# A change to a kernel

A Trainium2 kernel in raw Bass for eight cores. Each change is traced through the code before it is run; then its result is given, and at the end why.

## The inputs

From the reference program:

~~~python
D_MODEL = 1024
BATCH = 1
SEQ = 1024
DEPTH = 1
HG_HEADS = 4
HG_DK = 128
HG_DV = 128
HG_W = HG_HEADS * HG_DK
HG_VW = HG_HEADS * HG_DV
HG_CHUNK = 64
SB_HEADS = 8
SB_DH = 64
SB_W = SB_HEADS * SB_DH
DA_HEADS = 4
DA_DH = 64
DA_DV = 2 * DA_DH
DA_QK = DA_HEADS * 2 * DA_DH
DA_W = DA_HEADS * DA_DV
REL_BUCKETS = 32
REL_MAX_DIST = 128
D_FF = 2816
CONV_W = 3
Q_BLOCK = 128
N_BRANCH = 3
RMS_EPS = 1e-6
IN_SPLITS = (HG_W, HG_W, HG_VW, HG_VW,
             SB_W, SB_W, SB_W,
             DA_QK, DA_QK, DA_W,
             N_BRANCH * D_MODEL)
IN_WIDTH = sum(IN_SPLITS)
kernel_name = 'hybrid_hgrn2_stickbreak_diffattn_block'
_drawn_inputs = setup_inputs
def setup_inputs(seed: int = 0) -> dict:
    key = jax.random.key(seed)
    ks = jax.random.split(key, 18)
    def nrm(k, shape, scale):
        return jax.random.normal(k, shape, jnp.float32) * scale
    ff2 = 2 * D_FF
    return {
        'x': nrm(ks[0], (BATCH, SEQ, D_MODEL), 1.0),
        'attn_norm_w': 1.0 + nrm(ks[1], (DEPTH, D_MODEL), 0.05),
        'w_in': nrm(ks[2], (DEPTH, D_MODEL, IN_WIDTH), D_MODEL ** -0.5),
        'hgrn_lower_bounds': nrm(ks[3], (DEPTH, HG_W), 0.5),
        'hgrn_onorm_w': 1.0 + nrm(ks[4], (DEPTH, HG_DV), 0.05),
        'w_hgrn_out': nrm(ks[5], (DEPTH, HG_VW, D_MODEL), HG_VW ** -0.5),
        'w_sb_out': nrm(ks[6], (DEPTH, SB_W, D_MODEL), SB_W ** -0.5),
        'diff_lambda': nrm(ks[7], (DEPTH, 4, DA_DH), 0.1),
        'diff_onorm_w': 1.0 + nrm(ks[8], (DEPTH, DA_DV), 0.05),
        'w_diff_out': nrm(ks[9], (DEPTH, DA_W, D_MODEL), DA_W ** -0.5),
        'rel_bias': nrm(ks[10], (REL_BUCKETS, DA_HEADS), 0.5),
        'w_out': nrm(ks[11], (DEPTH, D_MODEL, D_MODEL), D_MODEL ** -0.5),
        'ffn_norm_w': 1.0 + nrm(ks[12], (DEPTH, D_MODEL), 0.05),
        'w_up': nrm(ks[13], (DEPTH, D_MODEL, ff2), D_MODEL ** -0.5),
        'conv_w': nrm(ks[14], (DEPTH, CONV_W, ff2), CONV_W ** -0.5),
        'conv_b': nrm(ks[15], (DEPTH, ff2), 0.01),
        'w_down': nrm(ks[16], (DEPTH, D_FF, D_MODEL), D_FF ** -0.5),
        'final_norm_w': 1.0 + nrm(ks[17], (D_MODEL,), 0.05),
    }
def setup_inputs(seed=0):
    import zlib
    import numpy as np
    out = dict(_drawn_inputs(seed))
    spreads = {}
    factors = {'hgrn_onorm_w': 3.697, 'conv_b': 8.0, 'diff_onorm_w': 3.813, 'ffn_norm_w': 3.15}
    for name, (base, spread) in spreads.items():
        noise = np.random.default_rng([zlib.crc32(name.encode()), seed]).standard_normal(out[name].shape)
        drawn = base * np.exp(spread * noise) if base else spread * noise
        out[name] = __import__('jax').numpy.asarray(drawn.astype(out[name].dtype))
    for name, factor in factors.items():
        out[name] = (out[name] * factor).astype(out[name].dtype)
    return out
~~~

## The kernel

This version passes the check below. Parts that the changes do not touch are left out, as marked.

~~~python
from contextlib import ExitStack
import math
import numpy as np
import concourse.bass as bass
from concourse import mybir
F32 = mybir.dt.float32
F32R = mybir.dt.float32r
I32 = mybir.dt.int32
ALU = mybir.AluOpType
ACT = mybir.ActivationFunctionType
AX = mybir.AxisListType
CORES = 8
P = 128
S = 1024
D = 1024
KT = D // P
HALF = 512
NT = S // P
HALO = 2
NQ = P + HALO
OWN = slice(HALO, NQ)
HEADS = 4
DH = 64
BT = 512 // P
LEVELS = 7
STEPS = LEVELS + 1
FT = 2816 // P
DOWN_LAG = 3
EPS = 1e-6
NEG = -1e30
CAUSAL = 3 * NEG
EXP_CAP = 40.0
QK_SCALE = DH ** -0.5
HG_SCALE = P ** -0.5
LAM_INIT = 0.8 - 0.6 * math.exp(0.0)
BUCKETS, MAX_DIST = 32, 128
EXP_LN = "natural_log_exp_and_others"
CHUNK = P
CHUNKS = S // CHUNK
X_SLOTS = 5
PARTIAL = 2
ROWS_AT = 6
OWN_FIRST, OWN_BETWEEN = 3, 4
X_SLOT = (0, 1, 2, 3, 4, 1, 0, 2)
NORMS = (1, 2, 3, 0, 4, 5, 6, 7)
PAST = S - P
ASC = S + 1
DESC = 2 * P - 1
ROW = ASC + DESC
HG, SB, DA = range(3)
W_IN = {"hq": 0, "hf": 4, "hv": 8, "hg": 12, "sq": 16, "sk": 20, "sv": 24, "dq": 28, "dk": 32, "dv": 36, "gate": 40}
SLOTS, LATE_SLOTS = 4, 3
RAW_SLOTS, W_RAW, K_RAW, V_RAW, A_RAW = 9, 8, 8, 1, 4
BANKS = 4
IN_FLIGHT = 12
DMA_SCRATCH = 1024
def mlp_sequence():
    out = []
    for f in range(FT + DOWN_LAG):
        ups = [("up", (f, 0)), ("up", (f, 1))] if f < FT else []
        downs = [("down", (f - DOWN_LAG,))] if f >= DOWN_LAG else []
        out += downs + ups if f == FT - 1 else ups + downs
    return out
def make_units():
    units = [("in", W_IN["hv"] + i) for i in range(4)]
    units += [("in", W_IN[w] + i) for w in ("hq", "hg", "hf") for i in range(4)]
    units += [("in", W_IN["sv"] + i) for i in range(4)]
    units += [("in", W_IN[w] + i) for i in range(4) for w in ("sq", "sk")]
    units += [("in", W_IN[w] + i) for w in ("dv", "dk", "dq") for i in range(4)]
    units += [("in", W_IN["gate"] + i) for i in range(3 * KT)]
    units += [("branch", b, j) for b in range(3) for j in range(KT // 2)]
    units += [("out", d) for d in range(KT)]
    for kind, args in mlp_sequence():
        units.append(("up", args[0] + FT * args[1]) if kind == "up" else ("down", args[0]))
    return units
UNITS = make_units()
AT = {u: n for n, u in enumerate(UNITS)}
def own_after(q):
    units = [(kind, u) for kind in "QG" for u in range(4)]
    at = q - OWN_FIRST
    return units[at:at + 1] if 0 <= at < OWN_BETWEEN else units[OWN_BETWEEN:] if q == CHUNKS - 1 else []
def rooted(q):
    return (2, 1)[q] if q < 2 else q + 1
def normed(q):
    return NORMS.index(q) + 1
def make_groups():
    groups = []
    add = lambda kind, args, unit, parts=KT: groups.append((kind, args, AT[unit], parts))
    values = lambda b, w: [add("V", (b, g, i), ("in", W_IN[w] + 2 * g)) for g in range(2) for i in range(NT)]
    col = lambda w, u: ("in", W_IN[w] + u)
    for q in range(CHUNKS):
        for half in range(2):
            add("V", (HG, half, q), ("in", W_IN["hv"] + 2 * half), KT if q else 2 * KT)
        for kind, u in own_after(q):
            add(kind, (HG, u), col("hq" if kind == "Q" else "hg", u))
    for u in range(4):
        for h in range(2):
            add("F", (u, h), col("hf", u))
    values(SB, "sv")
    for u in range(4):
        if u == 0:
            add("Q", (SB, u), col("sq", u))
        add("K", (SB, u, 0), col("sk", u))
        if u:
            add("Q", (SB, u), col("sq", u))
        add("K", (SB, u, 1), col("sk", u))
    values(DA, "dv")
    for u in range(4):
        for h in range(2):
            add("K", (DA, u, h), col("dk", u))
    for u in range(4):
        add("Q", (DA, u), col("dq", u))
    for n in range(3 * KT):
        add("gate", (n,), col("gate", n))
    for b in range(3):
        for d in range(KT):
            add("y", (b, d), ("branch", b, d // 2), BT)
    for d in range(KT):
        add("out", (d,), ("out", d))
    for f in range(FT):
        for i in range(2):
            add("up", (f, i), ("up", f + FT * i))
    return groups
GROUPS = make_groups()
GROUP_AT = {(kind, args): g for g, (kind, args, _, _) in enumerate(GROUPS)}
def last_unit(g, part):
    kind, args, unit, parts = GROUPS[g]
    if kind == "V":
        return 2 if args[2] == NT - 1 and part == parts - 1 else 0
    if kind in ("F", "K"):
        return 1 if args[-1] == 1 and part == parts - 1 else 0
    if kind == "y":
        return 1 if args[1] % 2 == 1 and part == parts - 1 else 0
    return 1 if part == parts - 1 else 0
def used_events():
    at = {AT["down", f]: ("down_ps", f + 1) for f in range(FT)}
    for g, (_, _, unit, parts) in enumerate(GROUPS):
        for i in range(last_unit(g, parts - 1)):
            at[unit + i] = ("done", g + 1)
    return at
USED = used_events()
assert len(USED) == len(UNITS)
def is_split(n):
    kind, *args = UNITS[n]
    parts = ("hv", "hf", "sv", "sk", "dv", "dk")
    return kind == "down" or (kind == "in" and any(W_IN[w] <= args[0] < W_IN[w] + 4 for w in parts))
SPLITS = [n for n in range(len(UNITS)) if is_split(n)]
SPLIT_OF = {n: i for i, n in enumerate(SPLITS)}
LATE = SPLIT_OF[AT["down", 0]]
def before(i):
    size, first = (SLOTS, 0) if i < LATE else (LATE_SLOTS, LATE)
    return SPLITS[i - size] if i - size >= first else None
def hi_by(i):
    return "act" if i >= LATE or i < SLOTS else "pool"
def lo_by(i):
    return "dve" if i < SLOTS else "pool"
def count_to(by, engine, i):
    return sum(by(m) == engine for m in range(i + 1))
def is_plain(g):
    return GROUPS[g][0] == "V" and GROUPS[g][1][0] != SB
HI_GROUPS = [g for g, group in enumerate(GROUPS) if group[0] in "VK" and not is_plain(g)]
def make_order():
    order = []
    state = {"split": 0, "used": 0, "part": 0, "hi": 0}
    waiting, consumed = [], set()
    def parts_of(*names, together=1):
        out = []
        for first in range(0, len(names), together):
            block = names[first:first + together]
            counts = [1 if name[0] == "down" else GROUPS[GROUP_AT[name]][3] for name in block]
            for part, name in [(part, name) for part in range(counts[0]) for name in block]:
                down, parts = name[0] == "down", counts[0]
                g = None if down else GROUP_AT[name]
                steps = [("down",) + name[1] if down else ("mm", g, part)]
                state["part"] += KT if down else 1
                unit, count = (AT["down", name[1][0]], 1) if down else (GROUPS[g][2], last_unit(g, part))
                consumed.update(range(unit, unit + count))
                while state["used"] in consumed:
                    state["used"] += 1
                at = state["split"]
                if state["part"] - state["hi"] >= HI_GAP and at < len(SPLITS):
                    if state["used"] > (AT["branch", DA, KT // 2 - 1] if before(at) is None else before(at)):
                        steps.append(("hi", at))
                        waiting.append((state["part"] + (LO_LAG if at >= LATE else 0), at))
                        state["split"] += 1
                        state["hi"] = state["part"]
                while waiting and waiting[0][0] <= state["part"]:
                    steps.append(("lo", waiting.pop(0)[1]))
                if part == parts - 1 and not down:
                    steps.insert(1 if name[0] == "out" else len(steps), ("evac", g))
                out.append(steps)
        return out
    def run(parts, between=()):
        between = list(between)
        for n, steps in enumerate(parts):
            while between and between[0][0] <= n:
                order.append(between.pop(0)[1])
            order.extend(steps)
        order.extend(step for _, step in between)
    state["split"] = SLOTS
    order.extend([("sq", 0), ("xw", 0), ("add", 0), ("hi", 0), ("lo", 0), ("sq", 1), ("add", 1), ("xw", 1), ("hi", 1)])
    leaving = []
    for q in range(CHUNKS):
        blocks = [parts_of(("V", (HG, half, q))) for half in range(2)] + [parts_of((kind, (HG, u))) for kind, u in own_after(q)]
        evacs = [step for parts in blocks for steps in parts for step in steps if step[0] == "evac"]
        blocks = [[[step for step in steps if step[0] != "evac"] for steps in parts] for parts in blocks]
        if q == 0:
            run(blocks[0], [(8, ("column",)), (8, ("sum", 0))] + [(13, step) for step in (
                ("sum", 1), ("root", 1), ("column_root",), ("root", 0), ("y", 1), ("lo", 1), ("norm", 1), ("own", 1), ("hi", 2), ("sq", 2),
                ("lo", 2), ("hi", 3), ("add", 2), ("xw", 2), ("lo", 3), ("sq", 3))])
            run(blocks[1])
        elif q == 1:
            run(blocks[0], [(4, ("sum", 2)), (4, ("root", 2)), (4, ("y", 2)), (4, ("norm", 2))])
            order.extend([("add", 3), ("xw", 3)] + leaving + [("sq", 4)])
            run(blocks[1], [(5, ("sum", 3)), (5, ("root", 3)), (5, ("y", 3)), (5, ("norm", 3)), (5, ("add", 4))])
        else:
            if q + 2 < CHUNKS:
                order.append(("xw", q + 2))
# ... lines 219 to 222 left out
            order.extend(leaving)
            if q + 3 < CHUNKS:
                order.extend([("sq", q + 3), ("add", q + 3)])
            run(blocks[0], [(4, ("rows",))] * (q == ROWS_AT))
            run(blocks[1], [(6, ("sum", q + 2))] * (q + 2 < CHUNKS))
            if q == CHUNKS - 1:
                order.extend(evacs[:2])
                for parts, step in zip(blocks[2:], evacs[2:]):
                    run(parts)
                    order.append(step)
                break
            for parts in blocks[2:]:
                run(parts)
        leaving = evacs
    order.append(("wait_start",))
    order.append(("hg_gate",))
    run(parts_of(("F", (0, 0)), ("F", (0, 1))))
# ... lines 240 to 242 left out
    levels = [(24, ("hg_diag",)), (30, ("hg_prep", 0)), (34, ("hg_diag_mm",)), (38, ("hg_prep", 1))]
# ... lines 244 to 246 left out
            levels.append((46 + 7 * l, ("hg_prep", l + 2)))
    levels += [(92, ("hg_inter",)), (99, ("hg_inter_mm",)), (102, ("hg_intra_mm",)),
               (102, ("fin", HG, 0)), (110, ("fin_mm", HG)), (110, ("fin", HG, 1))]
    run(parts_of(*[("V", (SB, g, i)) for g in range(2) for i in range(NT)]),
        [(3, ("hg_state", 2)), (17, ("hg_halo", 2)), (17, ("hg_turn", 3))] + levels[:1]
        + [(27, ("hg_state", 3))] + levels[1:3] + [(37, ("hg_halo", 3))] + levels[3:])
    order.append(("sb_setup",))
    run(parts_of(("Q", (SB, 0)), ("K", (SB, 0, 0)), ("K", (SB, 0, 1))))
    for u in range(1, 4):
        run(parts_of(("K", (SB, u, 0)), ("Q", (SB, u)), ("K", (SB, u, 1))),
            [(at, ("sb", NT * (u - 1) + j)) for j, at in enumerate((2, 5, 8, 10, 16, 18, 20, 22) if u == 1 else (2, 4, 6, 9, 15, 18, 20, 22))])
    run(parts_of(*[("V", (DA, 0, i)) for i in range(NT)]),
        [(7 + 4 * j, ("sb", NT * 3 + j)) for j in range(NT + SB_TAIL)])
    run(parts_of(*[("V", (DA, 1, i)) for i in range(NT)]))
    run(parts_of(*[("K", (DA, u, h)) for u in range(4) for h in range(2)]))
    order.append(("da_load",))
    run(parts_of(*[("Q", (DA, u)) for u in range(4)]))
# ... lines 264 to 290 left out
HI_GAP = 3
DA_FIRST, DA_REST = 24, 24
LO_LAG = 8
TRI, REST, W_EXP, W_LO, PV = 2, 3, 3, 4, 5
SB_TAIL = PV
SIG_TILES = ((0, 2 * KT), (2 * KT, 3 * KT))
NZ, NE, NS, NW = 5, 2, 3, 3
C_SLOTS = 4
SILU_LAG, A_LAG, A_HI_LAG, A_LO_LAG = 1, 1, 2, 2
MASK_COLS = 5 * P + 4 * NQ
ORDER = make_order()
def make_places():
    step_at = {}
    for at, step in enumerate(ORDER):
        step_at[step] = at
    group_end = {}
    for g, (_, _, unit, parts) in enumerate(GROUPS):
        for i in range(last_unit(g, parts - 1)):
            group_end[unit + i] = step_at["mm", g, parts - 1]
    def released(n):
        if n < SLOTS:
            return max(step_at["lo", n], step_at["mm", GROUP_AT["V", (HG, n // 2, 0)], 2 * KT - 1])
        return step_at["lo", SPLIT_OF[n]] if is_split(n) else group_end[n]
    slot = 0
    free = []
    for count, at in ((RAW_SLOTS, lambda i: 0),
                      (W_RAW, lambda i: group_end[SPLITS[LATE - SLOTS + i // 2]]),
                      (K_RAW, lambda i: step_at["da_logits", HEADS - 1, 1]),
                      (V_RAW, lambda i: step_at["da_pv", HEADS - 1]),
                      (A_RAW, lambda i: step_at["evac", GROUP_AT["y", (DA, KT - 1)]])):
# ... lines 321 to 323 left out
    places, issue, last = [], [], 0
    for n in range(len(UNITS)):
        at, slot = min(free)
        free.remove((at, slot))
        last = max(last, at, step_at["norm", 1] if n == SLOTS else 0)
# ... lines 329 to 332 left out
PLACES, ISSUED_AT = make_places()
def product(eng, out, a_hi, a_lo, b_hi, b_lo, start, stop):
    eng.matmul(out, a_hi, b_hi, start=start, stop=False, skip_group_check=True)
    eng.matmul(out, a_hi, b_lo, start=False, stop=False, skip_group_check=True)
    return eng.matmul(out, a_lo, b_hi, start=False, stop=stop, skip_group_check=True)
def f32(ap):
    return ap.bitcast(F32)
def at_least(eng, sem, value):
    if value > 0:
        eng.wait_ge(sem, value)
class Sems(dict):
    def __init__(self, nc, names):
        super().__init__((name, nc.alloc_semaphore(name)) for name in names.split())
SIGNALS = """
# ... lines 347 to 359 left out
def program(nc, dram, out):
    with ExitStack() as outer:
        sem = Sems(nc, SIGNALS)
        raw_in = [nc.alloc_semaphore(f"raw_in{i}") for i in range(IN_FLIGHT)]
        x_in = [nc.alloc_semaphore(f"x_in{i}") for i in range(X_SLOTS)]
        bias_rows = nc.dram_tensor("bias_rows", [HEADS, ROW], F32).ap()
        def sb(ctx, name, shape, dt=F32):
            return ctx.enter_context(nc.sbuf_tensor(name, shape, dt))
        stay = outer
        with ExitStack() as early:
            W = sb(early, "W", [P, SLOTS, 2, KT, P], F32R)
# ... lines 371 to 384 left out
        column = small[:, 56:57]
# ... lines 386 to 389 left out
        def filler(ctx, name, columns):
            sb(ctx, name, [P, columns])
        region_a, region_b = ExitStack(), ExitStack()
        hT = sb(region_a, "hT", [P, KT, 2, S], F32R)
        with ExitStack() as plain:
            v_plain = sb(plain, "v_plain", [P, NT, 2, 4 * P])
# ... lines 396 to 398 left out
            sq = sb(start, "sq", [P, 2, KT, CHUNK])
# ... lines 400 to 475 left out
        ps = [outer.enter_context(nc.psum_tensor(f"ps{i}", [P, 2 * HALF], F32)) for i in range(4)]
        bank = lambda b: ps[b // 2][:, (b % 2) * HALF:(b % 2 + 1) * HALF]
# ... lines 478 to 481 left out
        g_of = lambda kind, *args: GROUP_AT[kind, args]
# ... lines 483 to 489 left out
        def ring(i, part):
            return W[:, i % SLOTS, part] if i < LATE else W_late[:, (i - LATE) % LATE_SLOTS, part]
        def raw_of(n):
            slot = PLACES[n]
            for tiles, count in ((raw, RAW_SLOTS), (raw_w, W_RAW), (raw_k, K_RAW), (raw_v, V_RAW), (raw_a, A_RAW)):
                if slot < count:
                    return tiles[:, slot]
                slot -= count
        def x_of(q):
            return xr[X_SLOT[q]][:]
        def x_loaded(eng, q):
            eng.wait_ge(x_in[X_SLOT[q]], 16 if q < X_SLOTS else 32)
        def raw_loaded(eng, n):
            eng.wait_ge(raw_in[n % IN_FLIGHT], 16 * (n // IN_FLIGHT + 1))
        def split_wait(eng, i):
            engine = lo_by(i)
            eng.wait_ge(s[f"lo_{engine}"], count_to(lo_by, engine, i))
        def out_wait(eng, g):
            count = sum(is_plain(n) == is_plain(g) for n in range(g + 1))
            eng.wait_ge(s["values_out" if is_plain(g) else "evacuated"], count)
        def used_wait(eng, n):
            signal, count = USED[n]
            eng.wait_ge(s[signal], count)
        def make_hi(eng, i):
            raw_loaded(eng, SPLITS[i])
            if i >= LATE and before(i) is None:
                eng.wait_ge(s["m_sum"], 2 * KT)
            if before(i) is not None:
                used_wait(eng, before(i))
        def hi_wait(eng, i):
            engine = hi_by(i)
            eng.wait_ge(s[f"hi_{engine}"], count_to(hi_by, engine, i))
        def fin_tiles(b):
            if b == HG:
                return hg_o, tmp[:, 0:HEADS], by_head(logf[:, 0:HEADS * NQ])
            return da_o[:], by_head(lg[:, 0, 0:HEADS * NQ]), by_head(lg[:, 1, 0:HEADS * NQ])
        @block.sync
        def _(sp):
            def load_x(q):
                if q >= X_SLOTS:
                    sp.wait_ge(s["hT_lo"], normed(X_SLOT[q]))
                    if X_SLOT[q] < 2:
                        sp.wait_ge(s["own_ok"], 2 if X_SLOT[q] == 1 else 3)
                sp.dma_start(x_of(q), dram["x"][q]).then_inc(x_in[X_SLOT[q]], 16)
# ... lines 534 to 554 left out
            def load_bias(u):
                if u >= 2:
                    sp.wait_ge(s["lg_ok"], 1 + 4 * (u - 1))
                src = bias_rows[u, 2:2 + PAST]
                src = bass.AP(src.tensor, src.offset, [[1, P], [1, PAST]])
                sp.dma_start(bias[:, u % 2, P:S], src).then_inc(s[f"head_in{u % 2}"], 16)
# ... lines 561 to 616 left out
        def _(pool):
            pool.memset(ones[:], 1.0).then_inc(s["ones_ok"], 1)
            def copy(out_ap, in_ap):
                return pool.tensor_scalar(out_ap, in_ap, 1.0, 0.0, ALU.mult, ALU.add)
            def split_hi(n):
                if hi_by(n) == "pool":
                    make_hi(pool, n)
                    copy(ring(n, 0), raw_of(SPLITS[n])).then_inc(s["hi_pool"], 1)
            def split_lo(n):
                if lo_by(n) == "pool":
                    hi_wait(pool, n)
                    pool.tensor_tensor(ring(n, 1), raw_of(SPLITS[n]), f32(ring(n, 0)),
                                       ALU.subtract).then_inc(s["lo_pool"], 1)
            def head_bias(u):
                pool.wait_ge(s["head_in%d" % (u % 2)], 16 * (u // 2 + 1))
                pool.tensor_tensor(bias[:, u % 2, P:S], bias[:, u % 2, P:S], pad[:, P:S], ALU.add)
                copy(bias[:, u % 2, 0:P], own_bias[:, u]).then_inc(s["pad_ok"], 1)
            for step in ORDER:
# ... lines 635 to 639 left out
                elif kind == "hg_gate":
                    pool.wait_ge(s["rows_out"], 16)
                    pool.wait_ge(s["hT_lo"], CHUNKS)
                    pool.memset(suffix[:, 0:P], 0.0)
                    pool.memset(suffix[:, P:P + 1], NEG)
                    pool.memset(suffix[:, P + 1:P + 2], 0.0).then_inc(s["zeroed"], 1)
                    out_wait(pool, g_of("V", HG, 1, 0))
                    copy(v_own[:], v_plain[:, 0, 0]).then_inc(s["zeroed"], 1)
                elif kind == "hg_diag":
                    pool.wait_ge(s["arg_ok"], HEADS)
# ... lines 650 to 656 left out
                elif kind == "sb":
                    k = args[0]
                    i = k - W_EXP
                    if 0 <= i < HEADS * NT:
                        pool.wait_ge(s["w_ok"], i + 1)
                        at_least(pool, s["pv_ok"], i - NW + 1)
                        copy(w_hl[:, i % NW, 0], zc[:, i % NZ]).then_inc(s["w_hi"], 1)
                    if k < HEADS * NT:
                        pool.wait_ge(s["sp_ok"], k + 1)
# ... lines 666 to 689 left out
        def _(act):
            act.preload_act_table_set(EXP_LN)
            def split_hi(n):
                if hi_by(n) == "act":
                    make_hi(act, n)
                    act.activation(ring(n, 0), raw_of(SPLITS[n]), ACT.Copy).then_inc(s["hi_act"], 1)
            def evacuate(g):
                kind, args = GROUPS[g][:2]
                ps_g = bank(g % BANKS)
                if kind == "V":
                    b, half, i = args
                    act.wait_ge(s["done"], g + 1)
                    if b == SB and i == 0:
                        act.wait_ge(s["state_ps"], 2 * half + 2)
                    if b == DA and i == 0:
                        act.wait_ge(s["pv_ok"], 2 * NT * (half + 1))
                    cols = slice(2 * P * half, 2 * P * (half + 1))
                    if b == SB and i == 0 and half == 0:
                        act.wait_ge(s["zeroed"], 2)
                    if b == HG and i == 0:
                        act.wait_ge(s["col_step"], 3)
                        act.activation(v_plain[:, 0, 0, cols], ps_g[:, 0:2 * P], ACT.Identity, scale=column).then_inc(s["values_out"], 1)
                    elif b != SB:
                        act.activation(v_plain[:, i, 0, cols], ps_g[:, 0:2 * P], ACT.Copy).then_inc(s["values_out"], 1)
                    else:
                        act.activation(v[:, i, 0, cols], ps_g[:, 0:2 * P], ACT.Copy).then_inc(s["v_hi"], 1)
                elif kind == "K":
                    b, u, h = args
                    act.wait_ge(s["done"], g + 1)
# ... lines 719 to 721 left out
                    else:
                        act.wait_ge(s["pv_ok"], HEADS * NT)
                    cols = slice(HALF * h, HALF * (h + 1))
                    slot = k01[:, u % 2] if b == SB else keys(u)
                    act.activation(slot[:, 0, cols], ps_g, ACT.Copy).then_inc(s["v_hi"], 1)
                elif kind == "F":
                    u, h = args
# ... lines 729 to 731 left out
                    at_least(act, s["turned"], u)
                    act.activation(hge[:, cols], ps_g, ACT.Abs).then_inc(s["abs_ok"], 1)
                    act.wait_ge(s["abs_ok"], n + 1)
                    act.activation(hge[:, cols], hge[:, cols], ACT.Exp, scale=-1.0).then_inc(s["exp_ok"], 1)
                    act.wait_ge(s["exp_ok"], n + 1)
                    act.activation(hge[:, cols], hge[:, cols], ACT.Ln, bias=1.0).then_inc(s["lnf_ok"], 1)
                    if h == 1:
                        out_wait(act, g)
                        act.activation(f128[:, u:u + 1], logf[:, P:P + 1], ACT.Exp).then_inc(s["tiny_ok"], 1)
                        act.activation(k128[:, u:u + 1], hge[:, P:P + 1], ACT.Exp, scale=-1.0).then_inc(s["tiny_ok"], 1)
                        act.wait_ge(s["arg_ok"], u + 1)
                        act.activation(key4[:, u], hge[:, 0:P], ACT.Exp)
# ... lines 744 to 809 left out
            def stick(k):
                K = HEADS * NT
# ... lines 812 to 831 left out
            for step in ORDER:
# ... lines 833 to 939 left out
                elif kind == "norm3":
                    act.preload_act_table_set(EXP_LN)
                    for half in range(2):
                        cols = slice(HALF * half, HALF * (half + 1))
                        act.wait_ge(s["down_ps"], FT + half)
                        act.activation(flat(h2[:])[:, cols], T1[:, cols], ACT.Square,
                                       accum_out=ss3[:, half:half + 1]).then_inc(s["sq3_ok"], 1)
                        if half == 0:
                            act.wait_ge(s["sq3_ok"], 1)
                            act.activation(ss3[:, 0:1], ss3[:, 0:1], ACT.Identity, bias=eps, scale=1.0 / D).then_inc(s["mean3_ok"], 1)
                    act.wait_ge(s["sq3_ok"], 2)
                    act.wait_ge(s["mean3_ok"], 1)
                    act.activation(r3, ss3[:, 1:2], ACT.Ln, bias=ss3[:, 0:1], scale=1.0 / D).then_inc(s["ln3_ok"], 1)
                    act.wait_ge(s["ln3_ok"], 1)
                    act.activation(r3, r3, ACT.Exp, scale=-0.5).then_inc(s["r3_ok"], 1)
                    act.wait_ge(s["r3_ok"], 1)
                    act.wait_ge(s["yw3_ok"], 2)
                    act.activation(y3[:, HALF:D], y3[:, HALF:D], ACT.Identity, scale=r3).then_inc(s["y3_act"], 1)
        @block.vector
        def _(dve):
            def split_lo(n):
                if lo_by(n) == "dve":
                    hi_wait(dve, n)
                    dve.tensor_tensor(ring(n, 1), raw_of(SPLITS[n]), f32(ring(n, 0)),
                                      ALU.subtract).then_inc(s["lo_dve"], 1)
            def evacuate(g):
# ... lines 966 to 969 left out
                if kind == "V" or kind == "K":
                    dve.wait_ge(s["v_hi"], HI_GROUPS.index(g) + 1)
                    if kind == "V":
                        b, half, i = args
                        cols = slice(2 * P * half, 2 * P * (half + 1))
                        dst, src, ps_g = v[:, i, 1, cols], v[:, i, 0, cols], ps_g[:, 0:2 * P]
                    else:
                        b, u, h = args
                        cols = slice(HALF * h, HALF * (h + 1))
                        slot = k01[:, u % 2] if b == SB else keys(u)
                        dst, src = slot[:, 1, cols], slot[:, 0, cols]
                    dve.tensor_tensor(dst, ps_g, f32(src), ALU.subtract).then_inc(s["evacuated"], 1)
                elif kind == "F":
                    log_gates(g, *args)
                elif kind == "up":
                    up(2 * args[0] + args[1])
                else:
# ... lines 987 to 989 left out
                    elif kind == "G":
                        dve.tensor_copy(sg[:, args[1]], ps_g[:, 0:NQ]).then_inc(s["evacuated"], 1)
                    elif kind == "gate":
                        dve.tensor_copy(sig[:, args[0]], ps_g[:, 0:NQ]).then_inc(s["evacuated"], 1)
                    elif kind == "y":
                        merge(g, *args)
                    else:
                        d = args[0]
                        if d == 0:
                            dve.wait_ge(s["x_own_in"], 32)
                            dve.wait_ge(s["m_sum"], 2 * KT)
                        dve.tensor_tensor(x2[:, d], ps_g[:, 0:NQ], x_own[:, d], ALU.add).then_inc(s["evacuated"], 1)
            def queries(g, b, u):
                ps_g = bank(g % BANKS)
                if b == HG:
                    dve.tensor_scalar(q4[:, u], ps_g[:, OWN], HG_SCALE, None, ALU.mult)
                    dve.tensor_scalar(q_halo[:, u], ps_g[:, 0:HALO], HG_SCALE, None, ALU.mult).then_inc(s["evacuated"], 1)
                elif b == SB:
                    dve.wait_ge(s["q_hi"], 2 * u + 2)
# ... lines 1009 to 1053 left out
                dve.tensor_tensor(target, banks, sig[:, 2 * p:2 * p + 2], ALU.mult).then_inc(s["evacuated"], 2)
# ... lines 1055 to 1057 left out
            def tile_pair(p):
                return (tmp[:, 0:2], tmp[:, 2:4], y_pair[:])[p % 3]
            def add_pair(p):
                b, d = divmod(2 * p, KT)
                if p >= KT // 2:
                    out_wait(dve, g_of("y", b, d) + 1)
                    at_least(dve, s["m_sum"], 2 * p - 2 * KT + 2)
                    dve.tensor_tensor(m[:, d:d + 2], m[:, d:d + 2], tile_pair(p), ALU.add).then_inc(s["m_sum"], 2)
# ... lines 1066 to 1086 left out
            def keep(n):
                dve.wait_ge(s["step_ps"], n + 1)
                if n == 0:
                    dve.wait_ge(s["zeroed"], 3)
                    dve.wait_ge(s["levels_in"], 16)
                at_least(dve, s["keep_ok"], n)
                mask = LEVELS if n == 0 else n - 1
                dve.copy_predicated(score, levels[:, mask:mask + 1].to_broadcast([P, HEADS, P]),
                                    by_head(bank(4 + n % 2))).then_inc(s["keep_ok"], 1)
# ... lines 1096 to 1126 left out
            def stick(k):
                K = HEADS * NT
# ... lines 1129 to 1145 left out
            def negate_max(u):
                dve.wait_ge(s["lg_ok"], 1 + 4 * u + 4)
                dve.tensor_tensor(mx, half_mx[:, 0], half_mx[:, 1], ALU.max).then_inc(s["mx_ok"], 1)
                dve.wait_ge(s["mx_ok"], u + 1)
                dve.tensor_scalar(nm, mx, -1.0, None, ALU.mult).then_inc(s["nm_ok"], 1)
            def difference(u):
                n = 5 + 3 * u
                dve.wait_ge(s["p_ok"], 1 + 2 * u + 2)
                dve.reciprocal(rs, sm).then_inc(s["comb_ok"], 1)
                dve.wait_ge(s["comb_ok"], n)
                dve.tensor_tensor(rl, rs[:, 1:2], neg_lam, ALU.mult).then_inc(s["comb_ok"], 1)
                dve.tensor_scalar(lg[:, 0], lg[:, 0], rs[:, 0:1], None, ALU.mult).then_inc(s["comb_ok"], 1)
                dve.wait_ge(s["comb_ok"], n + 2)
                dve.scalar_tensor_tensor(out=lg[:, 0], in0=lg[:, 1], scalar=rl, in1=lg[:, 0], op0=ALU.mult,
                                         op1=ALU.add).then_inc(s["w_ready"], 1)
            for step in ORDER:
# ... lines 1162 to 1283 left out
                elif kind == "norm3":
                    dve.wait_ge(s["final_in"], 16)
                    for half in range(2):
                        cols = slice(HALF * half, HALF * (half + 1))
                        dve.wait_ge(s["sq3_ok"], half + 1)
                        dve.tensor_tensor(y3[:, cols], T1[:, cols], final_w[:, cols], ALU.mult).then_inc(s["yw3_ok"], 1)
                    dve.wait_ge(s["r3_ok"], 1)
# ... lines 1291 to 1293 left out
        def _(pe):
            def own_product(g, n, kt, moving, first, last):
                return pe.matmul(bank(g % BANKS)[:, 0:NQ], raw_of(n)[:, kt], moving, start=first, stop=last, skip_group_check=True)
            def raw_values(g, part):
                unit, k = GROUPS[g][2] + part // KT, part % KT
                if k == 0:
                    raw_loaded(pe, unit)
                    pe.wait_ge(s["xw_ok"], 1)
                cols = slice(P * (part // KT), P * (part // KT + 1))
                return pe.matmul(bank(g % BANKS)[:, cols], x_of(0)[:, k], raw_of(unit)[:, k], start=k == 0, stop=k == KT - 1,
                                 skip_group_check=True)
            def part_of(g, part):
# ... lines 1306 to 1308 left out
                if first:
                    if g >= BANKS:
                        out_wait(pe, g - BANKS)
                if kind == "V" and args[0] == HG and args[2] == 0:
                    mm = raw_values(g, part)
                elif first:
                    if is_split(n):
                        split_wait_all(SPLIT_OF[n] + (kind == "V"))
                    else:
                        raw_loaded(pe, n)
                if kind == "V" and args[0] == HG and args[2] == 0:
                    pass
                elif kind == "V":
                    b, half, i = args
                    if b == HG and half == 0 and first:
                        pe.wait_ge(s["hT_lo"], normed(i))
                    rows = slice(P * i, P * (i + 1))
                    slot = SPLIT_OF[n] % SLOTS
                    w_hi, w_lo = (W[:, slot:slot + 2, w, part] for w in range(2))
                    mm = product(pe, ps_g[:, 0:2 * P], hT[:, part, 0, rows], hT[:, part, 1, rows], w_hi, w_lo, first, last)
                elif kind in "FK":
                    cols = slice(HALF * args[-1], HALF * (args[-1] + 1))
                    mm = product(pe, ps_g, ring(SPLIT_OF[n], 0)[:, part], ring(SPLIT_OF[n], 1)[:, part], hT[:, part, 0, cols],
# ... lines 1332 to 1336 left out
                elif kind == "y":
                    b, d = args
                    if first and d == 0:
                        if b == SB:
                            pe.wait_ge(s["so_hi"], 2 * HEADS)
                        else:
                            pe.wait_ge(s["fin_o"], 1 if b == HG else 2)
                    kt = BT * (d % 2) + part
                    mm = own_product(g, n, kt, oT[b][:, part], first, last)
# ... lines 1346 to 1355 left out
            def down(f):
                n, last = AT["down", f], f == FT - 1
                n = SPLIT_OF[n]
                split_wait_all(n)
                pe.wait_ge(s["a_lo"], f + 1)
                for half in range(2):
                    cols = slice(HALF * half, HALF * (half + 1))
                    w_hi, w_lo = (flat(ring(n, part))[:, cols] for part in range(2))
                    mm = product(pe, T1[:, cols], a_hl[:, f, 0], a_hl[:, f, 1], w_hi, w_lo, False, last)
                    if half == 1 or last:
                        mm.then_inc(s["down_ps"], 1)
            def split_wait_all(n):
                for k in ({n, n - 1} if n else {n}):
                    split_wait(pe, k)
            def stick(k):
                K = HEADS * NT
# ... lines 1372 to 1405 left out
                if i >= 0:
                    u, j = divmod(i, NT)
                    pe.wait_ge(s["w_lo"], i + 1)
                    if j == 0:
                        at_least(pe, s["so_hi"], 2 * u)
                        out_wait(pe, g_of("V", SB, u // 2, NT - 1))
                    cols = slice(P * u, P * (u + 1))
                    mm = product(pe, bank(7)[:, 0:2 * NQ], v[:, j, 0, cols], v[:, j, 1, cols], w_hl[:, i % NW, 0],
                                 w_hl[:, i % NW, 1], j == 0, j == NT - 1)
                    mm.then_inc(s["pv_ok"], 1)
            for step in ORDER:
                kind, args = step[0], step[1:]
# ... lines 1418 to 1436 left out
                elif kind == "rows":
                    pe.wait_ge(s["rows_in"], 64)
                    pe.wait_ge(s["ln_ok"], CHUNKS)
                    for i in range(3):
                        cols = slice(HALF * i, min(ROW, HALF * (i + 1)))
                        pe.matmul(bank(5 + i)[0:HEADS, 0:cols.stop - cols.start], hot[:, ROW:ROW + HEADS], hot[:, cols],
                                  start=True, stop=True).then_inc(s["row_ps"], 1)
                elif kind == "hg_turn":
                    u = args[0]
                    if u == 0:
                        pe.wait_ge(s["row_ok"], 3)
                        pe.wait_ge(s["ln_ok"], CHUNKS)
                    pe.wait_ge(s["tiny_ok"], 2 * u + 2)
                    at_least(pe, s["krow_ok"], u)
# ... lines 1451 to 1457 left out
                elif kind == "hg_state":
                    u = args[0]
                    cols = slice(P * u, P * (u + 1))
                    if u == 0:
                        out_wait(pe, g_of("V", HG, 1, NT - 1))
                    pe.wait_ge(s["xT_ok"], u + 1)
                    at_least(pe, s["s128_ok"], u)
                    for i in range(1, NT):
# ... lines 1466 to 1468 left out
                    pe.matmul(bank(6)[:, P:2 * P], krow[:], v_plain[0:1, 1, 0, cols], start=True, stop=True,
                              skip_group_check=True).then_inc(s["state_ps"], 1)
                elif kind == "hg_halo":
                    u = args[0]
                    pe.wait_ge(s["s128_ok"], u + 1)
                    if u == 0:
                        out_wait(pe, g_of("Q", HG, HEADS - 1))
                    at = 2 * P + 2 * u
                    pe.matmul(bank(7)[:, at:at + 1], S129[:], q_halo[:, u, 0:1], start=True, stop=True, skip_group_check=True)
# ... lines 1478 to 1556 left out
                elif kind == "da_pv":
# ... lines 1558 to 1560 left out
                    pe.wait_ge(s["wT_dve"], u + 1)
                    pe.wait_ge(s["halo_put"], u + 1)
                    if u == 0:
                        out_wait(pe, g_of("V", DA, 1, NT - 1))
                    for j in range(NT):
                        mm = pe.matmul(bank(6)[:, 0:NQ], v_plain[:, j, 0, cols], wT[:, j], start=j == 0, stop=j == NT - 1,
                                       skip_group_check=True)
# ... lines 1568 to 1588 left out
    sb = np.concatenate([eye, own, 1 - own, past, 1 - past, neg.reshape(P, -1)], axis=1).astype(np.float32)
# ... lines 1590 to 1607 left out
def col_tiles(w):
    r, c = w.shape
    return w.reshape(r // P, P, c // P, P).transpose(2, 1, 0, 3)
def kernel(**inputs):
# ... lines 1612 to 1614 left out
    tiles = {"in": col_tiles(a["w_in"][0]), "out": col_tiles(a["w_out"][0]), "up": col_tiles(a["w_up"][0])}
# ... lines 1616 to 1633 left out
    for core in range(CORES):
        first = P * core
        earlier = x[:first][::-1]
        rows = np.concatenate([x[first:first + P], earlier, np.zeros((PAST - first, D), x.dtype)])
# ... lines 1638 to 1644 left out
    dram = {n: nc.dram_tensor("in_" + n, v.shape, mybir.dt.from_np(v.dtype), kind="ExternalInput").ap()
            for n, v in maps[0].items()}
    out = nc.dram_tensor("out0", (P, D), F32, kind="ExternalOutput").ap()
# ... lines 1648 to 1652 left out
~~~

## The check

Each version is built for the chip and then run in the instruction-level simulator with its race detector on. The run must end, and the outputs must be finite and agree with the reference within bounds. A version can fail by a data race, a semaphore race, a deadlock, NaN or inf, wrong values, a read of memory that it has not written, or a refusal by the build. The simulator fills memory that was never written with NaN and refuses most reads of bytes that still belong to an earlier tile.

## Change 1, to the kernel above

~~~diff
--- before.py
+++ after.py
@@ -48,6 +48,7 @@
 DESC = 2 * P - 1
 ROW = ASC + DESC
 HG, SB, DA = range(3)
+LEFT, RIGHT, BOTH = range(3)
 W_IN = {"hq": 0, "hf": 4, "hv": 8, "hg": 12, "sq": 16, "sk": 20, "sv": 24, "dq": 28, "dk": 32, "dv": 36, "gate": 40}
 SLOTS, LATE_SLOTS = 4, 3
 RAW_SLOTS, W_RAW, K_RAW, V_RAW, A_RAW = 9, 8, 8, 1, 4
@@ -83,14 +84,22 @@
     return (2, 1)[q] if q < 2 else q + 1
 def normed(q):
     return NORMS.index(q) + 1
+def value_order(b):
+    if b == HG:
+        return [(half, i) for i in range(NT) for half in ((LEFT, RIGHT) if i == 0 else (BOTH,))]
+    if b == DA:
+        return [(half, i) for half in (LEFT, RIGHT) for i in range(NT)]
+    return [(LEFT, i) for i in range(2)] + [(BOTH, i) for i in range(2, NT)] + [(RIGHT, i) for i in range(2)]
+def value_cols(half):
+    return slice(0, 4 * P) if half == BOTH else slice(2 * P * half, 2 * P * (half + 1))
 def make_groups():
     groups = []
     add = lambda kind, args, unit, parts=KT: groups.append((kind, args, AT[unit], parts))
-    values = lambda b, w: [add("V", (b, g, i), ("in", W_IN[w] + 2 * g)) for g in range(2) for i in range(NT)]
+    values = lambda b, w: [add("V", (b, half, i), ("in", W_IN[w] + 2 * (half == RIGHT))) for half, i in value_order(b)]
     col = lambda w, u: ("in", W_IN[w] + u)
     for q in range(CHUNKS):
-        for half in range(2):
-            add("V", (HG, half, q), ("in", W_IN["hv"] + 2 * half), KT if q else 2 * KT)
+        for half in [half for half, i in value_order(HG) if i == q]:
+            add("V", (HG, half, q), ("in", W_IN["hv"] + 2 * (half == RIGHT)), KT if q else 2 * KT)
         for kind, u in own_after(q):
             add(kind, (HG, u), col("hq" if kind == "Q" else "hg", u))
     for u in range(4):
@@ -126,7 +135,10 @@
 def last_unit(g, part):
     kind, args, unit, parts = GROUPS[g]
     if kind == "V":
-        return 2 if args[2] == NT - 1 and part == parts - 1 else 0
+        b, half, i = args
+        ends = {(HG, BOTH, NT - 1): 4, (SB, BOTH, NT - 1): 2, (SB, RIGHT, 1): 2, (DA, LEFT, NT - 1): 2,
+                (DA, RIGHT, NT - 1): 2}
+        return ends.get(args, 0) if part == parts - 1 else 0
     if kind in ("F", "K"):
         return 1 if args[-1] == 1 and part == parts - 1 else 0
     if kind == "y":
@@ -197,11 +209,23 @@
                 order.append(between.pop(0)[1])
             order.extend(steps)
         order.extend(step for _, step in between)
+    def run_chunk(blocks, first=(), middle=(), second=()):
+        if len(blocks) == 2:
+            run(blocks[0], first)
+            order.extend(middle)
+            run(blocks[1], second)
+        else:
+            run(blocks[0], [(at // 2, step) for at, step in first] + [(KT // 2, step) for step in middle]
+                + [(KT // 2 + at // 2, step) for at, step in second])
+    def wide(steps):
+        return [(at if at <= 16 else 16 + (at - 16) // 2 if at <= 112 else at - 48, step) for at, step in steps]
+    values = lambda b: parts_of(*[("V", (b, half, i)) for half, i in value_order(b)])
     state["split"] = SLOTS
     order.extend([("sq", 0), ("xw", 0), ("add", 0), ("hi", 0), ("lo", 0), ("sq", 1), ("add", 1), ("xw", 1), ("hi", 1)])
     leaving = []
     for q in range(CHUNKS):
-        blocks = [parts_of(("V", (HG, half, q))) for half in range(2)] + [parts_of((kind, (HG, u))) for kind, u in own_after(q)]
+        chunk = [half for half, i in value_order(HG) if i == q]
+        blocks = [parts_of(("V", (HG, half, q))) for half in chunk] + [parts_of((kind, (HG, u))) for kind, u in own_after(q)]
         evacs = [step for parts in blocks for steps in parts for step in steps if step[0] == "evac"]
         blocks = [[[step for step in steps if step[0] != "evac"] for steps in parts] for parts in blocks]
         if q == 0:
@@ -210,9 +234,9 @@
                 ("lo", 2), ("hi", 3), ("add", 2), ("xw", 2), ("lo", 3), ("sq", 3))])
             run(blocks[1])
         elif q == 1:
-            run(blocks[0], [(4, ("sum", 2)), (4, ("root", 2)), (4, ("y", 2)), (4, ("norm", 2))])
-            order.extend([("add", 3), ("xw", 3)] + leaving + [("sq", 4)])
-            run(blocks[1], [(5, ("sum", 3)), (5, ("root", 3)), (5, ("y", 3)), (5, ("norm", 3)), (5, ("add", 4))])
+            run_chunk(blocks[:1], [(4, ("sum", 2)), (4, ("root", 2)), (4, ("y", 2)), (4, ("norm", 2))],
+                      [("add", 3), ("xw", 3)] + leaving + [("sq", 4)],
+                      [(5, ("sum", 3)), (5, ("root", 3)), (5, ("y", 3)), (5, ("norm", 3)), (5, ("add", 4))])
         else:
             if q + 2 < CHUNKS:
                 order.append(("xw", q + 2))
@@ -223,15 +247,14 @@
             order.extend(leaving)
             if q + 3 < CHUNKS:
                 order.extend([("sq", q + 3), ("add", q + 3)])
-            run(blocks[0], [(4, ("rows",))] * (q == ROWS_AT))
-            run(blocks[1], [(6, ("sum", q + 2))] * (q + 2 < CHUNKS))
+            run_chunk(blocks[:1], [(4, ("rows",))] * (q == ROWS_AT), (), [(6, ("sum", q + 2))] * (q + 2 < CHUNKS))
             if q == CHUNKS - 1:
-                order.extend(evacs[:2])
-                for parts, step in zip(blocks[2:], evacs[2:]):
+                order.extend(evacs[:1])
+                for parts, step in zip(blocks[1:], evacs[1:]):
                     run(parts)
                     order.append(step)
                 break
-            for parts in blocks[2:]:
+            for parts in blocks[1:]:
                 run(parts)
         leaving = evacs
     order.append(("wait_start",))
@@ -247,17 +270,15 @@
             levels.append((46 + 7 * l, ("hg_prep", l + 2)))
     levels += [(92, ("hg_inter",)), (99, ("hg_inter_mm",)), (102, ("hg_intra_mm",)),
                (102, ("fin", HG, 0)), (110, ("fin_mm", HG)), (110, ("fin", HG, 1))]
-    run(parts_of(*[("V", (SB, g, i)) for g in range(2) for i in range(NT)]),
+    run(values(SB), wide(
         [(3, ("hg_state", 2)), (17, ("hg_halo", 2)), (17, ("hg_turn", 3))] + levels[:1]
-        + [(27, ("hg_state", 3))] + levels[1:3] + [(37, ("hg_halo", 3))] + levels[3:])
+        + [(27, ("hg_state", 3))] + levels[1:3] + [(37, ("hg_halo", 3))] + levels[3:]))
     order.append(("sb_setup",))
     run(parts_of(("Q", (SB, 0)), ("K", (SB, 0, 0)), ("K", (SB, 0, 1))))
     for u in range(1, 4):
         run(parts_of(("K", (SB, u, 0)), ("Q", (SB, u)), ("K", (SB, u, 1))),
             [(at, ("sb", NT * (u - 1) + j)) for j, at in enumerate((2, 5, 8, 10, 16, 18, 20, 22) if u == 1 else (2, 4, 6, 9, 15, 18, 20, 22))])
-    run(parts_of(*[("V", (DA, 0, i)) for i in range(NT)]),
-        [(7 + 4 * j, ("sb", NT * 3 + j)) for j in range(NT + SB_TAIL)])
-    run(parts_of(*[("V", (DA, 1, i)) for i in range(NT)]))
+    run(values(DA), [(7 + 4 * j, ("sb", NT * 3 + j)) for j in range(NT + SB_TAIL)])
     run(parts_of(*[("K", (DA, u, h)) for u in range(4) for h in range(2)]))
     order.append(("da_load",))
     run(parts_of(*[("Q", (DA, u)) for u in range(4)]))
@@ -643,7 +664,7 @@
                     pool.memset(suffix[:, 0:P], 0.0)
                     pool.memset(suffix[:, P:P + 1], NEG)
                     pool.memset(suffix[:, P + 1:P + 2], 0.0).then_inc(s["zeroed"], 1)
-                    out_wait(pool, g_of("V", HG, 1, 0))
+                    out_wait(pool, g_of("V", HG, RIGHT, 0))
                     copy(v_own[:], v_plain[:, 0, 0]).then_inc(s["zeroed"], 1)
                 elif kind == "hg_diag":
                     pool.wait_ge(s["arg_ok"], HEADS)
@@ -699,20 +720,21 @@
                 if kind == "V":
                     b, half, i = args
                     act.wait_ge(s["done"], g + 1)
-                    if b == SB and i == 0:
-                        act.wait_ge(s["state_ps"], 2 * half + 2)
+                    if b == SB and (half, i) in ((LEFT, 0), (BOTH, 2)):
+                        act.wait_ge(s["state_ps"], 2 if half == LEFT else HEADS)
                     if b == DA and i == 0:
-                        act.wait_ge(s["pv_ok"], 2 * NT * (half + 1))
-                    cols = slice(2 * P * half, 2 * P * (half + 1))
-                    if b == SB and i == 0 and half == 0:
+                        act.wait_ge(s["pv_ok"], 2 * NT if half == LEFT else HEADS * NT)
+                    cols = value_cols(half)
+                    ps_g = ps_g[:, 0:cols.stop - cols.start]
+                    if b == SB and i == 0 and half == LEFT:
                         act.wait_ge(s["zeroed"], 2)
                     if b == HG and i == 0:
                         act.wait_ge(s["col_step"], 3)
-                        act.activation(v_plain[:, 0, 0, cols], ps_g[:, 0:2 * P], ACT.Identity, scale=column).then_inc(s["values_out"], 1)
+                        act.activation(v_plain[:, 0, 0, cols], ps_g, ACT.Identity, scale=column).then_inc(s["values_out"], 1)
                     elif b != SB:
-                        act.activation(v_plain[:, i, 0, cols], ps_g[:, 0:2 * P], ACT.Copy).then_inc(s["values_out"], 1)
+                        act.activation(v_plain[:, i, 0, cols], ps_g, ACT.Copy).then_inc(s["values_out"], 1)
                     else:
-                        act.activation(v[:, i, 0, cols], ps_g[:, 0:2 * P], ACT.Copy).then_inc(s["v_hi"], 1)
+                        act.activation(v[:, i, 0, cols], ps_g, ACT.Copy).then_inc(s["v_hi"], 1)
                 elif kind == "K":
                     b, u, h = args
                     act.wait_ge(s["done"], g + 1)
@@ -971,8 +993,8 @@
                     dve.wait_ge(s["v_hi"], HI_GROUPS.index(g) + 1)
                     if kind == "V":
                         b, half, i = args
-                        cols = slice(2 * P * half, 2 * P * (half + 1))
-                        dst, src, ps_g = v[:, i, 1, cols], v[:, i, 0, cols], ps_g[:, 0:2 * P]
+                        cols = value_cols(half)
+                        dst, src, ps_g = v[:, i, 1, cols], v[:, i, 0, cols], ps_g[:, 0:cols.stop - cols.start]
                     else:
                         b, u, h = args
                         cols = slice(HALF * h, HALF * (h + 1))
@@ -1313,19 +1335,20 @@
                     mm = raw_values(g, part)
                 elif first:
                     if is_split(n):
-                        split_wait_all(SPLIT_OF[n] + (kind == "V"))
+                        split_wait_all(SPLIT_OF[n] + (0 if kind != "V" else 3 if args[1] == BOTH else 1))
                     else:
                         raw_loaded(pe, n)
                 if kind == "V" and args[0] == HG and args[2] == 0:
                     pass
                 elif kind == "V":
                     b, half, i = args
-                    if b == HG and half == 0 and first:
+                    if b == HG and first:
                         pe.wait_ge(s["hT_lo"], normed(i))
                     rows = slice(P * i, P * (i + 1))
                     slot = SPLIT_OF[n] % SLOTS
-                    w_hi, w_lo = (W[:, slot:slot + 2, w, part] for w in range(2))
-                    mm = product(pe, ps_g[:, 0:2 * P], hT[:, part, 0, rows], hT[:, part, 1, rows], w_hi, w_lo, first, last)
+                    tiles = 4 if half == BOTH else 2
+                    w_hi, w_lo = (W[:, slot:slot + tiles, w, part] for w in range(2))
+                    mm = product(pe, ps_g[:, 0:tiles * P], hT[:, part, 0, rows], hT[:, part, 1, rows], w_hi, w_lo, first, last)
                 elif kind in "FK":
                     cols = slice(HALF * args[-1], HALF * (args[-1] + 1))
                     mm = product(pe, ps_g, ring(SPLIT_OF[n], 0)[:, part], ring(SPLIT_OF[n], 1)[:, part], hT[:, part, 0, cols],
@@ -1408,7 +1431,7 @@
                     pe.wait_ge(s["w_lo"], i + 1)
                     if j == 0:
                         at_least(pe, s["so_hi"], 2 * u)
-                        out_wait(pe, g_of("V", SB, u // 2, NT - 1))
+                        out_wait(pe, g_of("V", SB, *((BOTH, NT - 1) if u < 2 else (RIGHT, 1))))
                     cols = slice(P * u, P * (u + 1))
                     mm = product(pe, bank(7)[:, 0:2 * NQ], v[:, j, 0, cols], v[:, j, 1, cols], w_hl[:, i % NW, 0],
                                  w_hl[:, i % NW, 1], j == 0, j == NT - 1)
@@ -1459,7 +1482,7 @@
                     u = args[0]
                     cols = slice(P * u, P * (u + 1))
                     if u == 0:
-                        out_wait(pe, g_of("V", HG, 1, NT - 1))
+                        out_wait(pe, g_of("V", HG, BOTH, NT - 1))
                     pe.wait_ge(s["xT_ok"], u + 1)
                     at_least(pe, s["s128_ok"], u)
                     for i in range(1, NT):
@@ -1561,7 +1584,7 @@
                     pe.wait_ge(s["wT_dve"], u + 1)
                     pe.wait_ge(s["halo_put"], u + 1)
                     if u == 0:
-                        out_wait(pe, g_of("V", DA, 1, NT - 1))
+                        out_wait(pe, g_of("V", DA, RIGHT, NT - 1))
                     for j in range(NT):
                         mm = pe.matmul(bank(6)[:, 0:NQ], v_plain[:, j, 0, cols], wT[:, j], start=j == 0, stop=j == NT - 1,
                                        skip_group_check=True)
~~~

### Trace

1. Hunks in order.
 - Constants: `LEFT, RIGHT, BOTH = range(3)`.
 - `value_order`, `value_cols`, `make_groups`: new value groups; BOTH covers 512 columns of one bank.
 - `last_unit`: decides which units a group retires; feeds `USED`, `group_end` and `state["used"]`.
 - `make_order`: `run_chunk`, `wide`, `values`; chunk loop and SB/DA runs re-placed.
 - Pool: `out_wait` for `v_own`.
 - ACT and DVE `evacuate`: columns, `state_ps` and `pv_ok` waits.
 - PE: split wait, `hT_lo` wait, 4-slot moving operand; three `out_wait` targets (stick, `hg_state`, `da_pv`).

2. Group numbers. HG chunk 0 gives g0 (LEFT) and g1 (RIGHT), 16 parts each. Chunk 1 is g2 and chunk 2 is g3. Chunk 3 is g4 plus Q0 = g5, chunk 4 g6 and g7, chunk 5 g8 and g9, chunk 6 g10 and g11. Chunk 7 is g12 plus four G groups g13 to g16. F takes g17 to g24. SB values are g25, g26 (LEFT 0, 1), g27 to g32 (BOTH 2 to 7), g33, g34 (RIGHT 0, 1): 2·8 + 6·8 + 2·8 = 80 parts. DA keeps LEFT 0..7, then RIGHT 0..7.

3. Is the wide product legal? `W[:, slot:slot + tiles, w, part]` with tiles = 4 needs slot 0. SPLITS begin hv 0..3, hf 4..7, sv 8..11, sk 12..15, dv 16..19. BOTH takes the LEFT unit, so its slot is 0 % 4 or 8 % 4, both 0. SB RIGHT takes split 10, slot 2, slice 2:4. The moving operand is 4·128 = 512 columns, and the output is 512 fp32 = 2048 bytes, exactly one bank, which is the Trainium skill's PSUM limit for a matmul. F and K groups already write 512 columns of the same banks. Legal.

4. Are all four weight tiles ready? BOTH adds 3, so for HG `split_wait_all(3)` waits `lo_dve` for 4 and 3; for SB it waits splits 11 and 10 on `lo_pool` (counts 8 and 7). One engine issues each of those counts in order, and the lower splits precede them. In ORDER, ("lo", 3) stands in chunk 0's list before `run(blocks[1])`. Split 11 needs hf3 used, which F (3,1) retires, and `HI_GAP` is long past since split 10; its hi and lo are emitted at F's last part, before SB. Every producer is therefore earlier in ORDER.

5. Could the ring be overwritten under a reader? The keys of `ends`: (HG, BOTH, 7) retires 4 units, the hv four. (SB, BOTH, 7) retires sv0, sv1, and (SB, RIGHT, 1) retires sv2, sv3. sv0 and sv1 are read by LEFT 0, 1 and BOTH only, with BOTH 7 last; sv2 and sv3 by BOTH and then RIGHT, with RIGHT 1 last. `make_hi` calls `used_wait`, so split 4 waits `done` ≥ 13, split 12 waits for `done` 33 and split 14 for 35. TensorE matmuls complete in program order by the skill page, so these counts cover earlier reads too. `len(USED) == len(UNITS)` still holds: 4 hv, 2 + 2 sv, 2 + 2 dv.

6. Do splits 4 to 7 arrive in time for F? They can begin only at g12's last part. ("hi", 4) with its ("lo", 4) lands there, then one pair each three parts in the 32 G parts. The filter strips only "evac" steps, so all four precede F. Split 8 needs `used` past hf0; hq and hg are retired by then.

7. Chunk order and bank reuse. In chunk 1, `run_chunk` gets one block: first steps before part 2, middle before part 4, second before part 6, so relative order is kept. The leaving evacs of g0 and g1 fall in that middle. g4 waits on g0 and g5 on g1, both done in chunk 1. g8 waits on g4, evacuated at the head of chunk 4's run. g14 and g15 wait on g10 and g11, which leave at the head of chunk 7. g16 waits on g12, which `order.extend(evacs[:1])` places right after BOTH 7; the zip pairs `blocks[1:]` with G0..G3. At chunk 6, ("rows",) sits at part 2; the `sum` of chunk 7 was placed in chunk 5 at part 7. The root/norm lines 219 to 222 are left out but unchanged in position.

8. Chunk readiness. BOTH waits `hT_lo` ≥ `normed(i)`: 1 for chunk 1, 2 for chunk 2, 8 for chunk 7. It now applies to every non-raw HG group, and `norm` 2 is placed in chunk 1 before its use. Nothing is read early.

9. The SB evacuation overwriting HG values. The waits suggest that `v` and `v_plain` share bytes; the allocation of `v` is left out. Under that reading, `hg_state` u reads `v_plain[:, i, 0, cols]` with 128 columns of head u. LEFT 0 and 1 write columns 0:256, after `state_ps` ≥ 2 (heads 0, 1). BOTH 2 writes all 512 and waits `HEADS` = 4, the same number that the old right half required (2·1 + 2). RIGHT 0 and 1 follow on ACT, a strict FIFO queue whose earlier instruction already waited for 4. `v_own` copies row 0 first: LEFT 0 waits `zeroed` ≥ 2, and row 0 columns 256: come later still.

10. Can BOTH 2 block on a later `hg_state` 3? `wide` maps 17 to 16, 24 to 20, 27 to 21, 30 to 23, 34 to 25, 37 to 26, 92 to 54, 99 to 57, 102 to 59, 110 to 63. BOTH 2 is parts 16 to 23 and its evac follows part 23; `hg_state` 3 is issued before part 21. `hg_halo` 2 and `hg_turn` 3 at 16 precede it, with `hg_diag` at 20, as before. The map never reverses order, so the HG chain keeps its own sequence, and ACT's wait points backwards in ORDER. No cycle forms from it.

11. Counting waits. `HI_GROUPS` follows group order, and ACT increments `v_hi` in that order. Plain groups in HG are L0, R0, B1..B7 = 9; `hg_gate` waits `values_out` 2 through RIGHT 0, and `hg_state` 0 waits 9 through BOTH 7. In `stick`, heads 0 and 1 need rows 0, 1 LEFT and rows 2 to 7 BOTH, so the count through (BOTH, 7) covers them. Heads 2 and 3 also need RIGHT 0, 1, covered by (RIGHT, 1). `evacuated` is raised by DVE after the low part, hence after the ACT high part.

12. ACT and DVE operands: `ps_g` is cut to 256 or 512 columns, matching `value_cols`. `column` is still a per-partition scale. DVE reads one PSUM input and one SBUF input, so the one-PSUM-input limit is met.

13. DA: the merged run has 64 parts per half; the last `sb` step lies at 7 + 4·12 = 55, inside LEFT as before. RIGHT 0 waits `pv_ok` 32, reached by that step (36 − 5 = item 31). `released` still finds ("V", (HG, 0 or 1, 0)) with part 15. `load_unit` and the end of `make_places` are left out; the positions they consume come from the same ORDER.

14. Weighing: no fault met in the printed lines. The riskiest access is the 512-column BOTH write over HG values, closed by `act.wait_ge(s["state_ps"], 2 if half == LEFT else HEADS)` with `hg_state` 3 placed ahead. The remaining doubt is in the hidden level steps and slot places. The version is expected to pass.

Verdict before the run: it passes the check (chance of passing: 85 in 100).

### Result

The version failed with a data race.

~~~text
PsumBankConflict: PSUM bank conflict (core 0): DVE READ(ps0) and the earlier PE WRITE(ps0) both use PSUM bank 1, partitions 0-31, and nothing orders them: the earlier instruction is PE instruction #2329 and engine DVE is only synchronized with PE instructions through #2325.
Prior Instruction I-6146 :  PE Matmult out=[dt.float32@ps0_set+512:[[1024, 128], [1, 130]]] in=[dt.float32@oT0_set+390:[[520, 128], [1, 130]], dt.float32@raw_w_set+3456:[[8192, 128], [1, 128]]] start_tensor_calc=False stop_tensor_calc=True tile_size=(128, 128) tile_position=(0, 0)  update:S[done]++1
Current Instruction I-2863 : DVE TensorTensor out=[dt.float32@m_set:[[1040, 128], [1, 260]]] in=[dt.float32@ps0_set:[[1024, 128], [512, 2], [1, 130]], dt.float32@sig_set:[[3120, 128], [1, 260]]] op=AluOpType.mult  update:S[evacuated]+=2
~~~

## Trying a fix

The DVE product for gates 0 and 1 (`m` and `sig` at offset 0) reads banks 0 and 1 of `ps0`. PE #2329 writes bank 1 from `oT0` at 390, which is part 3, with `done`: the last part of a y group. The change leaves 9 + 8 HG, 8 F and 10 SB value groups, then 12, 16, 8, 4 and 24: y starts at group 99, where it was 112. So y (HG, 0), (HG, 1), (HG, 2) use banks 3, 0, 1. The merge, whose bank choice is left out, likely waits for group 100 and still reads an aligned pair, so group 101 races. The new `value_order` set this off. A repair must add one group, making y start at 100, out at 124 and up at 132. Splitting HG chunk 1 again does it and restores that chunk's former schedule.

~~~diff
--- before.py
+++ after.py
@@ -87,5 +87,5 @@
 def value_order(b):
     if b == HG:
-        return [(half, i) for i in range(NT) for half in ((LEFT, RIGHT) if i == 0 else (BOTH,))]
+        return [(half, i) for i in range(NT) for half in ((LEFT, RIGHT) if i < 2 else (BOTH,))]
     if b == DA:
         return [(half, i) for half in (LEFT, RIGHT) for i in range(NT)]
@@ -235,5 +235,5 @@
             run(blocks[1])
         elif q == 1:
-            run_chunk(blocks[:1], [(4, ("sum", 2)), (4, ("root", 2)), (4, ("y", 2)), (4, ("norm", 2))],
+            run_chunk(blocks, [(4, ("sum", 2)), (4, ("root", 2)), (4, ("y", 2)), (4, ("norm", 2))],
                       [("add", 3), ("xw", 3)] + leaving + [("sq", 4)],
                       [(5, ("sum", 3)), (5, ("root", 3)), (5, ("y", 3)), (5, ("norm", 3)), (5, ("add", 4))])
~~~

Group 100 starts y on bank 0, so each merged pair again fills one `ps` tensor, for either a group-based or a pair-based choice. Chunk 1 takes the two-block path of `run_chunk`. Bank reuse still looks backwards: group 6 waits on 2, evacuated at chunk 2, and group 17 on 13, evacuated before the G groups. Counts follow `GROUPS`. The remaining risk is a later fault hidden by this one, or a left-out line that assumes other group numbers. Chance of passing: 88 in 100.

The patched version passed the check.

The run confirms that starting `y` at group 100 cures the fault; the patched version was not run on a chip. It does not show whether an even start is enough or a multiple of four is needed. "A repair must add one group" is too strong: another count, or a merge that reads each group's own bank, could serve. The merge's bank choice and the left-out steps were guessed at. Only HG chunk 1 gives up its wide product.

## Why change 1 failed

A pair merged by one operand must fill one `ps` tensor, so its first group must be even. That follows from the two-bank operand in the message and from `bank(b)`, which puts two banks in each `ps`. Before the change, 112 protected the merge. At 99 the pair for d=0 and d=1 lay in banks 3 and 0, while the merge read banks 0 and 1, and bank 1 belonged to group 101 (d=2). The message agrees: a y group is four matmuls, so #2325, four before #2329, fits the end of group 100, the last one that DVE had waited for.

A chip is harmed: the Trainium skill's PSUM page says colliding engines raise `PSUM_COLLISION` and a colliding reader mostly gets wrong data. Even without overlap, d=0's product in bank 3 would stay unread by its own pair's merge.

The trace in hindsight. Step 2 renumbered the groups correctly but stopped at g34 and the DA order, and step 7 tested bank reuse only within the HG chunks. Neither carried the new count to `add("y", (b, d), ("branch", b, d // 2), BT)`. The assumption was that any numbering is safe while each group waits for g − 4. The printed merge line warns against it: one operand feeds `sig[:, 2 * p:2 * p + 2]` and releases two groups with `.then_inc(s["evacuated"], 2)`. Step 14's "no fault met in the printed lines" should have prompted that recount; its riskiest access and its remaining doubt, the hidden level steps and slot places, were the wrong ones. The recounted numbers of steps 2, 5, 11 and 13 hold. In the patched version, chunk 1 has two groups again and chunks 2 to 7 keep BOTH.

To carry over. When a change alters how many groups precede a consumer that reads two rotating PSUM banks as one operand, recount the first group number at that consumer and check that each pair still falls inside one PSUM tensor, the one that the consumer's operand names.
